# A change to a kernel

A Trainium2 kernel in raw Bass. Each change is traced through the code before it is run; then its result is given, and at the end why.

## The inputs

From the reference program:

~~~python
D_MODEL = 1024
BATCH = 1
SEQ = 256
DEPTH = 2
CTX_LEN = 256
GRID_W = 64
Q_BLOCK = 128
ROPE_THETA = 10000.0
EPS = 1e-6
MLA_HEADS = 6
MLA_Q_RANK = 256
MLA_KV_RANK = 128
MLA_NOPE = 64
MLA_ROPE = 32
MLA_V = 64
MLA_WIDTH = MLA_HEADS * MLA_V
GQA_HEADS = 6
GQA_KV_HEADS = 2
GQA_HEAD_DIM = 64
GQA_WIDTH = GQA_HEADS * GQA_HEAD_DIM
CONV_CH = 256
CONV_K = 31
MIX_WIDTH = MLA_WIDTH + GQA_WIDTH + CONV_CH
L_MLA_KV = 0
L_MLA_KR = L_MLA_KV + MLA_KV_RANK
L_GQA_K = L_MLA_KR + MLA_ROPE
L_GQA_V = L_GQA_K + GQA_KV_HEADS * GQA_HEAD_DIM
KV_COLS = L_GQA_V + GQA_KV_HEADS * GQA_HEAD_DIM
OFF_MLA_Q = 0
OFF_KV = OFF_MLA_Q + MLA_Q_RANK
OFF_GQA_Q = OFF_KV + KV_COLS
OFF_CONV = OFF_GQA_Q + GQA_WIDTH
OFF_GATE = OFF_CONV + 2 * CONV_CH
IN_COLS = OFF_GATE + MIX_WIDTH
N_MIXERS = 3
DA_HEADS = 8
DA_HEAD_DIM = 64
DA_V_DIM = 2 * DA_HEAD_DIM
ROPE_F = DA_HEAD_DIM // 4
FN_GROUPS = 8
FN_GROUP_DIM = D_MODEL // FN_GROUPS
HY_ORDER = 2
HY_EMB = 33
HY_BANDS = (HY_EMB - 1) // 2
def setup_inputs(seed=0):
    out = dict(first_inputs(seed))
    for name, value in second_inputs(seed + 1).items():
        if name != "x":
            out[name + "_2"] = value
    return out
def setup_inputs(seed=0):
    import zlib
    import numpy as np
    out = dict(_drawn_inputs(seed))
    spreads = {}
    factors = {'ctx': 3.001,
     'norm_w': 5.288,
     'b_mod': 4.539,
     'mla_q_norm': 7.526,
     'mla_kv_norm': 8.0,
     'gqa_q_norm': 8.0,
     'gqa_k_norm': 8.0,
     'conv_dw_b': 8.0,
     'conv_ln_w': 8.0,
     'conv_ln_b': 8.0,
     'conv_pw_b': 8.0,
     'norm1_g_2': 8.0,
     'norm2_g_2': 3.69,
     'attn_lq1_2': 5.543,
     'attn_lk1_2': 8.0,
     'attn_subln_g_2': 8.0,
     'fnet_b_o_2': 7.095,
     'final_g_2': 2.839}
    for name, (base, spread) in spreads.items():
        noise = np.random.default_rng([zlib.crc32(name.encode()), seed]).standard_normal(out[name].shape)
        drawn = base * np.exp(spread * noise) if base else spread * noise
        out[name] = __import__('jax').numpy.asarray(drawn.astype(out[name].dtype))
    for name, factor in factors.items():
        out[name] = (out[name] * factor).astype(out[name].dtype)
    return out
~~~

## The kernel

This version passes the check below. Parts that the changes do not touch are left out, as marked.

~~~python
from contextlib import ExitStack
import math
import numpy as np
import concourse.bass as bass
from concourse import mybir
F32 = mybir.dt.float32
F32R = mybir.dt.float32r
I32 = mybir.dt.int32
U32 = mybir.dt.uint32
ALU = mybir.AluOpType
ACT = mybir.ActivationFunctionType
AX_X = mybir.AxisListType.X
P = 128
D = 1024
KT = D // P
LAT = 256
# ... lines 17 to 31 left out
EXPERTS = 8
SLOTS = 96
GROUPS = SLOTS // 32
OVER = 5
# ... lines 36 to 38 left out
RING = 4
FRONT_RING = 3
MOE_RING = 8
# ... lines 42 to 52 left out
FILL = [[(0, 2), (1, 0), (1, 1)], [(1, 2), (2, 0), (2, 1)], [(2, 4), (2, 5), (3, 0), (3, 1), (3, 2)]]
NORM_FILL = {2: [(2, 2)], 3: [(2, 3)], 4: [(3, 3)], 5: [(3, 4)], 6: [(3, 5)]}
# ... lines 55 to 108 left out
def weight_chunks(a):
    def cols(w, c0, c1):
        return [(w[:, c0:c1].rearrange("(k p) n -> p k n", p=P), c1 - c0, 0)]
    def mods(parts):
        out = []
        for m, part in parts:
            w = (a["w_mod"][0], a["w_mod"][1], a["ada_w_2"][0], a["ada_w_2"][1])[m]
            out += [(f"mod{m}.{c}", cols(w, 512 * c, 512 * c + 512)) for c in (2 * part, 2 * part + 1)]
        return out
# ... lines 118 to 127 left out
    qkv = [(f"qkv{c}", cols(a["attn_w_qkv_2"][0], 512 * c, 512 * c + 512)) for c in range(6)]
    wo = [(f"wo{c}", cols(a["attn_w_o_2"][0], 512 * c, 512 * c + 512)) for c in range(2)]
    ff = []
    for c in range(FF_CHUNKS):
        ff.append((f"w1.{c}", cols(a["ff_w1_2"][0], 512 * c, 512 * c + 512)))
        ff.append((f"w3.{c}", cols(a["ff_w3_2"][0], 512 * c, 512 * c + 512)))
# ... lines 134 to 140 stand in the diff
    chunks = weight_chunks(a)
    index = {}
    for i, (name, _) in enumerate(chunks):
        index.setdefault(name, []).append(i)
# ... lines 145 to 151 stand in the diff
    used_last[FRONT_RING] = front
    for i in range(front, len(chunks)):
        slots.append(min(used_last, key=used_last.get))
        used_last[slots[i]] = use_rank(i)
    landed_at, earlier, total, loads = [], [], [0] * RING, [0] * RING
    for i, (_, parts) in enumerate(chunks):
        earlier.append(loads[slots[i]])
        loads[slots[i]] += 1
        total[slots[i]] += 16 * len(parts)
        landed_at.append(total[slots[i]])
    moe_slots = list(range(RING, LATE_SLOT)) + sorted(used_last, key=used_last.get) + [LATE_SLOT]
    with ExitStack() as ctx:
        def sb(name, shape, dt=F32):
            return ctx.enter_context(nc.sbuf_tensor(name, shape, dt))
        def sem(name):
            return ctx.enter_context(nc.semaphore(name))
        S_SCRATCH = 21400
        with ExitStack() as under:
            ring, H, modrow, scratch = [under.enter_context(nc.sbuf_tensor(name, shape, F32)) for name, shape in (
                ("ring", [P, RING * SLOT]), ("H", [P, KT, TOK]), ("modrow", [P, 2, 512]), ("scratch", [P, S_SCRATCH]))]
            X = under.enter_context(nc.sbuf_tensor("X", [P, KT, TOK], F32))
        ring_r, H_r, modrow_r, scratch_r = [sb(name, shape, F32R) for name, shape in (
            ("ring_r", [P, RING * SLOT]), ("H_r", [P, KT * TOK]), ("modrow_r", [P, KT, P]), ("scratch_r", [P, S_SCRATCH]))]
# ... lines 175 to 217 left out
        UP = view(14848, 2, 2, ROW)
# ... lines 219 to 245 left out
        FF_SUM = sb("ff_sum", [P, 3, LAT])
# ... lines 247 to 254 left out
        M0 = (MOE_RING - RING) * SLOT
        H2T = view(M0, 2, D)
        HIDDEN_T = [view(M0 + 2048 + 1536 * i, GROUPS, (4, 3)[i] * P) for i in range(2)]
        ROUTED = view(M0 + 2048, 512)
        flat = "p k t -> p (k t)"
        SIL = H[:, :, :].rearrange(flat)[:, 0:1536].rearrange("p (n c) -> p n c", n=GROUPS)
        HIDDEN = H[:, :, :].rearrange(flat)[:, 1536:3072].rearrange("p (n c) -> p n c", n=GROUPS)
        QUARTER = H[:, :, :].rearrange(flat)[:, 3072:3328]
        HE = modrow[:, :, :].rearrange("p a n -> p (a n)")[:, 0:KT * SLOTS].rearrange("p (k s) -> p k s", k=KT)
        slot_gate = sb("slot_gate", [P, 1])
        slot_next = sb("slot_next", [P, 2])
        slot_row = sb("slot_row", [P, 1], I32)
        result_row = sb("result_row", [P, 1], I32)
        PICK = sb("pick", [P, 2, SLOTS])
        OF_SLOT = sb("of_slot", [P, 2, 3])
        RESULT = H2T[:, 1, :]
        result_rows = nc.dram_tensor("result_rows", (1 + 2 * LAT, D), F32).ap()
# ... lines 272 to 277 stand in the diff
        R0 = M0 + 2048 + 1536 + 1152
        LG = view(R0, 2, 8)
        MX = view(R0 + 16, 2, 8)
# ... lines 281 to 292 left out
        SELR = view(R0 + 170, OVER)
        LISTF = view(R0 + 176, 32)
        OF_EXPERT = sb("of_expert", [P, 2, EXPERTS, 2])
        GW, RESULT_ROWS = OF_EXPERT[:, :, :, 0], OF_EXPERT[:, :, :, 1]
        IXU = sb("IXU", [P, 2, 8], U32)
        LIST = sb("LIST", [1, 32], I32)
        L_PASSES, L_EXTRA, L_OFFSET = 14, 15, 16
        bank = [ctx.enter_context(nc.psum_tensor(f"bank{b}", [P, 512], F32)) for b in range(8)]
        ident = tab[:, T_ID:T_ID + P]
        ones = tab[:, T_ONES:T_ONES + P]
        rot = tab[:, T_ROT:T_ROT + P]
        rot32 = tab[64:96, T_ROT32:T_ROT32 + 32]
        cos, sin = tab[:, T_COS:T_COS + LAT], tab[:, T_SIN:T_SIN + LAT]
# ... lines 306 to 308 left out
        silu_bank = sem("silu_bank")
        silu_done = sem("silu_done")
        mult_bank = sem("mult_bank")
        mult_done = sem("mult_done")
        turned = sem("turned")
        tokens_ready = sem("tokens_ready")
        tokens_taken = sem("tokens_taken")
        select_ready = sem("select_ready")
        select_taken = sem("select_taken")
        gate_set = sem("gate_set")
        down_taken = sem("down_taken")
        quarter_ready = sem("quarter_ready")
        rows_turned = sem("rows_turned")
        weights_landed = [sem(f"weights_landed{s}") for s in range(MOE_RING)]
        weights_used = [sem(f"weights_used{s}") for s in range(MOE_RING)]
# ... lines 324 to 345 left out
        rope_ready = sem("rope_ready")
# ... lines 347 to 367 left out
        pick_ready = sem("pick_ready")
# ... lines 369 to 375 left out
        slot_rows_ready = sem("slot_rows_ready")
# ... lines 377 to 380 left out
        result_stored = sem("result_stored")
        gate_row_stored = sem("gate_row_stored")
        wide_landed = sem("wide_landed")
        chosen_landed = [sem(f"chosen_landed{tt}") for tt in range(2)]
        sum_ready = sem("sum_ready")
# ... lines 386 to 391 stand in the diff
            return TOK if l == 0 else LAT
        def streams(n):
            return [(s, s * LAT, (s + 1) * LAT) for s in range(n // LAT)]
        def attention_steps(units, fill, rope=0):
            sent = 0
            for s in range(units + 3):
# ... lines 398 to 412 left out
                if due:
                    yield "mod first", fill[sent]
# ... lines 415 to 443 left out
        WIDE = (512, 384)
# ... lines 445 to 482 left out
        HALVES1 += [(f"qkv{c}", 0, 256 * half, 256 * half + 256) for c in range(4) for half in range(2)]
        HALVES1 += [(f"qkv{c}", 0, None, half) for c in (4, 5) for half in range(2)]
        OUT1, LAYER1, QKV1 = 11, 15, 30
        WO1 = len(HALVES1)
        HALVES1 += [(f"wo{c}", 0, 256 * half, 256 * half + 256) for c in range(2) for half in range(2)]
# ... lines 488 to 502 left out
            return ring_r[:, o:o + rows * width].rearrange("p (k n) -> p k n", k=rows)
        SPLIT_BEFORE = SPLIT1 + len(FF_HALVES)
        assert len(moe_order()) == 3 * MOE_RING
# ... lines 506 to 511 stand in the diff
        def row(v):
            return v.rearrange("(a d) -> a d", a=1)
        small_loads = [(rows[r:r + src.shape[0], :], src) for r, src in (
# ... lines 515 to 517 left out
            (R_BMOD, a["b_mod"].rearrange("l (r d) -> (l r) d", d=D)),
            (R_ADA, a["ada_b_2"].rearrange("l (r d) -> (l r) d", d=D)))]
        small_loads += [(srows[r:r + src.shape[0], :], src) for r, src in (
# ... lines 521 to 536 left out
        def _(sp):
            sp.dma_start(xin[:, 0:2, :], a["x"][0].rearrange("(t p) d -> p t d", p=P)).then_inc(x_landed, 16)
            sp.dma_start(xin[:, 2:4, :], a["ctx"][0].rearrange("(t p) d -> p t d", p=P)).then_inc(x_landed, 16)
            for i, (_, parts) in enumerate(chunks):
                s = slots[i]
                if earlier[i]:
                    sp.wait_ge(weights_used[s], earlier[i])
                if s == FRONT_RING and earlier[i] == 1:
                    sp.wait_ge(hi_used, WO1)
                if i == len(FIRST) * 2 + 1:
                    sp.dma_start(tab[:, T_FRONT:T_ALL], table[:, T_FRONT:T_ALL]).then_inc(table_rest_landed, 16)
                    for dst, src in late_loads:
                        sp.dma_start(dst, src).then_inc(late_landed, 16)
                for src, width, off in parts:
                    k = src.shape[1]
                    dst = ring[:, s * SLOT + off:s * SLOT + off + k * width].rearrange("p (k n) -> p k n", k=k)
                    sp.dma_start(dst, src).then_inc(weights_landed[s], 16)
            def pass_loads(e, it):
                for c, (kind, st, q) in enumerate(moe_order()):
                    s = moe_slots[c % MOE_RING]
                    sp.wait_ge(weights_used[s], it * 3 + (used_base[s] + c // MOE_RING))
                    sp.dma_start(moe_slot(s, kind, st), moe_source(kind, e, st, q)).then_inc(weights_landed[s], 16)
            with sp.Fori(0, EXPERTS) as e:
                pass_loads(e, e)
            sp.wait_ge(list_ready, 1)
            extra = sp.value_load(LIST[0:1, L_EXTRA:L_EXTRA + 1], min_val=0, max_val=OVER)
            with sp.If(extra > 0):
                with sp.Fori(0, extra) as r:
                    expert = sp.value_load(LIST[0:1, bass.ds(r + EXPERTS, 1)], min_val=0, max_val=EXPERTS - 1)
# ... lines 566 to 569 left out
        def _(pool):
            for dst, src in small_loads[1::2]:
                pool.dma_start(dst, src).then_inc(vectors2_landed, 16)
            nc.gpsimd.memset(UP_FLAT, 0.0).then_inc(zeros_set, 1)
            pool.wait_ge(zeros_set, 1)
            pool.dma_start(token_rows[0:1, :], UP_FLAT[0:1, 0:D]).then_inc(zero_row_stored, 16)
            pool.dma_start(result_rows[0:1, :], UP_FLAT[0:1, 0:D]).then_inc(result_stored, 16)
# ... lines 577 to 582 stand in the diff
            with nc.allow_non_contiguous_dma(reason="one column of 1024 gates becomes a row"):
                pool.dma_start(gate_row.rearrange("o (k p) -> p (o k)", p=P), mod[3][:, 5 * KT:6 * KT, 0])                    .then_inc(gate_row_stored, 16)
            pool.wait_ge(gate_row_stored, 16)
            for wide, row_ in ((GATE_WIDE, gate_row), (FINAL_WIDE, a["final_g_2"].rearrange("(o n) -> o n", o=1))):
                pool.dma_start(wide, row_.broadcast_to([P, D]).rearrange("p (a c) -> p a c", c=LAT)).then_inc(wide_landed, 16)
# ... lines 588 to 606 stand in the diff
                    r = 1 + LAT * choice + P * tt
                    pool.dma_start(CHOSEN[:, tt, choice, :], result_rows[r:r + P, :]).then_inc(chosen_landed[tt], 16)
        @block.tensor
        def _(pe):
# ... lines 611 to 614 left out
            def product(out_, w, x_, first, last):
                m = nc.tensor.matmul(out_, w, x_, start=first, stop=last)
                if release and not last:
                    m.then_inc(release.pop(0), 1)
                return m
            def split_product(bk, w, both, x_hi, first, last):
                product(bk[:, :].rearrange("p (a n) -> p a n", a=2), w[0], both, first, False)
                return product(bk[:, LAT:2 * LAT], w[1], x_hi, False, last)
# ... lines 623 to 627 left out
            def group(parts, out_of, paced=None):
                b, _ = start()
                for i, (w, x_) in enumerate(parts):
                    if paced is not None:
                        pe.wait_ge(h_ready, paced + i + 1)
                    m = product(out_of(bank[b]), w, x_, i == 0, i == len(parts) - 1)
# ... lines 634 to 646 left out
            def mod_half(mp, half):
                m, part = mp
# ... lines 649 to 773 left out
            def layer1(l):
# ... lines 775 to 805 left out
                scaled = [((g_scale + i) % 8, (g_scale + i) // 8 + 1) for i in range(6)]
# ... lines 807 to 811 left out
                for i in range(1, 6):
                    pe.wait_ge(bank_taken[scaled[i][0]], scaled[i][1])
# ... lines 814 to 825 left out
                pe.wait_ge(bank_taken[scaled[0][0]], scaled[0][1])
# ... lines 827 to 838 left out
                pe.wait_ge(rope_ready, 8 * l + 5)
                score_turns, copy_turns = {}, {}
                for what, u in attention_steps((24, 12)[l], FILL[l], 3):
# ... lines 842 to 853 left out
                    if what == "scores" and u == (12, 6)[l]:
                        pe.wait_ge(rope_ready, 8 * (l + 1))
# ... lines 856 to 980 left out
            pe.wait_ge(rope_ready, 16 + 2 * DA_HEADS)
# ... lines 982 to 1116 left out
            def gather_half(half):
                for k in range(4):
                    for tt in range(2):
                        f = P * (4 * half + k)
                        last = product(bank[5 + half][:, SLOTS * k:SLOTS * k + SLOTS], H2T[:, tt, f:f + P],
                                       PICK[:, tt, :], tt == 0, tt == 1)
                last.then_inc(tokens_ready, 1)
            def select(b):
                for tt in range(2):
                    last = product(bank[b][0:SLOTS, 0:3], PICK[:, tt, :], OF_SLOT[:, tt, :], tt == 0, tt == 1)
                last.then_inc(select_ready, 1)
# ... lines 1128 to 1131 left out
            pe.sem_inc(rows_turned, 1)
            pe.wait_ge(pick_ready, 1)
# ... lines 1134 to 1141 left out
            for c, column in ((0, T_PART), (OVER, T_LIMIT)):
                nc.tensor.matmul(bank[b][0:1, c:c + OVER], tab[0:2 * EXPERTS, column:column + 1],
                                 SELR[0:2 * EXPERTS, :], start=True, stop=True)
            nc.tensor.matmul(bank[b][0:1, 2 * OVER:2 * OVER + 1], tab[0:2 * EXPERTS, T_ONES:T_ONES + 1],
                             OVR[0:2 * EXPERTS, :], start=True, stop=True).then_inc(bank_ready[b], 1)
            for g in range(t.g - 8, t.g):
# ... lines 1148 to 1154 stand in the diff
                    assert what == (kind, st, q), (what, kind, st, q)
                    s, turn = moe_slots[c % MOE_RING], c // MOE_RING
                    pe.wait_ge(weights_landed[s], j * 48 + (landed_base[s] + 16 * (turn + 1)))
                    return s, moe_slot(s, kind, st)
                def tiles(dst, own, other, w, column, last_column, first, last):
                    for g in range(GROUPS):
                        product(dst[32 * g:32 * g + 32, :], own(g), w[:, column:column + dst.shape[-1]], first, last)
                    return product(dst[P - 32:P, :], other, w[:, last_column:last_column + dst.shape[-1]], first, last)
                def up(b0, kind, st, taken, ready, before=lambda r: None, after=lambda q: None):
                    n = WIDE[st]
                    for q in range(4):
                        s, w = moe_chunk(kind, st, q)
                        for r in range(GROUPS):
                            if q == 0:
                                before(r)
                                pe.wait_ge(taken, j * 6 + (3 * st + r + 1))
                            for kl in range(2):
                                k = 2 * q + kl
                                strips = w[:, kl, :].rearrange("p (c s i) -> p s c i", s=4, i=32)
                                for strip in range(4):
                                    m = product(bank[b0 + r][32 * strip:32 * strip + 32, 0:n],
# ... lines 1176 to 1178 left out
                        if q < 3:
                            m.then_inc(weights_used[s], 1)
                        else:
                            release.append(weights_used[s])
                        after(q)
                def turn_tokens():
                    pe.wait_ge(tokens_landed, j * 16 + 16)
                    for half in range(2):
                        pe.wait_ge(silu_done, j * 6 + (7 + half))
                        for k in range(4):
                            f = P * (4 * half + k)
                            last = nc.tensor.transpose(bank[half][:, SLOTS * k:SLOTS * k + SLOTS],
                                                       GATHERED[0:SLOTS, f:f + P], ident[0:SLOTS, 0:SLOTS])
                        last.then_inc(tokens_ready, 1)
                def down(st, q):
                    s, w = moe_chunk("w2", st, q)
                    rows = (4, 3)[st]
                    hidden = HIDDEN_T[st]
                    if q == 0:
                        pe.wait_ge(turned, j * 6 + (3 * st + 6))
                    for i in range(rows):
                        first, last = (st, q, i) == (0, 0, 0), (st, q, i) == (1, 3, rows - 1)
                        def part(g):
                            return hidden[:, g, 32 * (rows * q + i):32 * (rows * q + i) + 32]
                        for r in range(GROUPS):
                            dst = bank[6 + r // 2][:, LAT * (r % 2):LAT * (r % 2) + LAT]
# ... lines 1205 to 1210 stand in the diff
                        pe.wait_ge(pick_ready, 2)
                        select(7)
                up(0, "w1", 0, silu_done, silu_bank, after=first_select if first else lambda q: None)
                pe.wait_ge(pick_ready, j + 3)
                pe.wait_ge(mult_done, j * 6 + 3)
                pe.wait_ge(select_taken, j + 1)
                select(5)
                up(3, "w3", 0, mult_done, mult_bank,
                   lambda r: pe.wait_ge(select_taken, j + 2) if r == GROUPS - 1 else None)
                up(0, "w1", 1, silu_done, silu_bank)
                pe.wait_ge(down_taken, j * 3 + 3)
                down(0, 0)
                down(0, 1)
                up(3, "w3", 1, mult_done, mult_bank)
                down(0, 2)
# ... lines 1226 to 1240 stand in the diff
        def _(act):
            t = Turns()
            chained = [0]
            counts = {"scaled": 0}
            def link(ins):
                chained[0] += 1
                ins.then_inc(act_chain, 1)
                act.wait_ge(act_chain, chained[0])
            act.dma_start(tab[:, 0:T_FRONT], table[:, 0:T_FRONT]).then_inc(table_landed, 16)
            for dst, src in small_loads[::2]:
                act.dma_start(dst, src).then_inc(vectors_landed, 16)
            def take(func, dst, src, b, n, **kw):
                act.wait_ge(bank_ready[b], n + 1)
                nc.scalar.activation(dst, src, func, **kw).then_inc(bank_taken[b], 1)
            def mix_high(k, t0, t1, b, n):
                act.wait_ge(bank_taken[b], n + 1)
                nc.scalar.activation(H_HI[:, k, t0:t1], GATE[:, k, t0:t1], ACT.Copy).then_inc(mix_hi, 1)
            def copy_and_square(dst, dsq, src, b, n):
                act.wait_ge(bank_ready[b], n + 1)
                nc.scalar.activation(dst, src, ACT.Copy)
                nc.scalar.activation(dsq, src, ACT.Square).then_inc(bank_taken[b], 1)
            def mod_step(what, mc):
                b, n = t.next()
                if what == "mod first":
                    take(ACT.Copy, modrow[:, 0, :], bank[b][:, :], b, n)
# ... lines 1266 to 1280 left out
            def norm(i, written, ahead=lambda k: None, after_seed=lambda: None, between=lambda: None):
# ... lines 1282 to 1293 left out
                if i in (1, 3):
                    for s, t0, t1 in streams(n_tok):
                        for k in range(KT):
                            if s == 0 or k < KT - 1:
                                counts["scaled"] += 1
                                act.wait_ge(scaled_ready, counts["scaled"])
# ... lines 1300 to 1306 left out
                for k in range(KT):
                    if k < KT - 1:
                        counts["scaled"] += 1
                        act.wait_ge(scaled_ready, counts["scaled"])
# ... lines 1311 to 1323 left out
            def split1(n):
# ... lines 1325 to 1329 left out
                else:
                    act.wait_ge(weights_used[FRONT_RING], 1)
                nc.scalar.activation(high1(n), raw1(n, ring), ACT.Copy).then_inc(hi_ready, 1)
            def ff_split(n):
# ... lines 1334 to 1337 left out
                nc.scalar.activation(ff_high(n), ff_half(n, ring), ACT.Copy).then_inc(hi_ready, 1)
            def hidden_high(pair):
                if pair >= 0:
                    for i in range(2 * pair, 2 * pair + 2):
                        nc.scalar.activation(HID_HI[:, i, :], HID[:, i, :], ACT.Copy).then_inc(hidden_hi_ready, 1)
            def layer1(l):
                nq = queries(l)
                first = LAYER1 * l
# ... lines 1346 to 1408 left out
                act.wait_ge(rope_ready, 8 * l + 1)
# ... lines 1410 to 1450 left out
            for s in range(2):
                nc.scalar.activation(cond[:, s, :, 2:4], vec[:, :, R_C + 2 * s:R_C + 2 * s + 2],
                                     ACT.Silu).then_inc(cond_ready, 1)
# ... lines 1454 to 1538 left out
            for n, (name, half) in enumerate(FF_HALVES[:FF_OWN]):
                if name.startswith("w1"):
                    ups_ = [t.next(), t.next()]
                    for j, (b, bn) in enumerate(ups_):
# ... lines 1543 to 1545 left out
                        nc.scalar.activation(FF_SUM[:, j, :], bank[b][:, 0:LAT], ACT.Copy).then_inc(part_ready, 1)
                    for j, (b, bn) in enumerate(ups_):
# ... lines 1548 to 1550 left out
                        nc.scalar.activation(SI2[:, j, :], FF_SUM[:, j, :], ACT.Silu).then_inc(silu_ready, 1)
                    hidden_high(n // 2 - 1)
                elif name.startswith("w3"):
                    used = [t.next(), t.next()]
                    for j, (b, bn) in enumerate(used):
                        act.wait_ge(bank_ready[b], bn + 1)
                        nc.scalar.activation(HID[:, n - 1 + j, :], bank[b][:, 0:LAT], ACT.Copy).then_inc(part_ready, 1)
# ... lines 1558 to 1573 left out
            def mixed_high(g, b, n):
                act.wait_ge(bank_taken[b], n + 1)
                nc.scalar.activation(HN_HI[:, g, :], FF_SUM[:, g % 3, :], ACT.Copy).then_inc(mixed_hi_ready, 1)
            folded = []
            for g in range(KT):
# ... lines 1579 to 1581 left out
                nc.scalar.activation(EVEN[:, g % 2, 0:FOLD], bank[b][:, 0:FOLD], ACT.Copy).then_inc(even_ready, 1)
# ... lines 1583 to 1589 left out
            take(ACT.Copy, ROUTED[:, 0:LAT], bank[b][:, 0:LAT], b, n)
            t.skip(2)
            for i in range(4):
                b, n = t.next()
                take(ACT.Copy, H2T[:, i // 2, 512 * (i % 2):512 * (i % 2) + 512], bank[b][:, :], b, n)
            for i in range(4):
                b, n = t.next()
                take(ACT.Copy, X_ROWS[:, 2 * i:2 * i + 2, :], bank[b][:, :].rearrange("p (a c) -> p a c", a=2), b, n)
# ... lines 1598 to 1600 left out
            def tokens(b0, turn):
                for half in range(2):
                    act.wait_ge(tokens_ready, turn + half)
                    nc.scalar.activation(HE[:, 4 * half:4 * half + 4, :],
                                         bank[b0 + half][:, 0:4 * SLOTS].rearrange("p (k s) -> p k s", k=4),
                                         ACT.Copy).then_inc(tokens_taken, 1)
# ... lines 1607 to 1629 stand in the diff
                nc.scalar.activation(root[:, 1, tt:tt + 1], root[:, 0, tt:tt + 1], ACT.Abs_reciprocal_sqrt,
                                     scale=1.0 / D, bias=tab[:, T_EPS:T_EPS + 1]).then_inc(seed_ready, 1)
            for tt in range(2):
                act.wait_ge(final_root, tt + 1)
                nc.scalar.activation(OUT[:, tt, 0:512], CHOSEN[:, tt, 1, 0:512], ACT.Identity,
# ... lines 1635 to 1641 left out
        def _(dve):
# ... lines 1643 to 1647 left out
            def link(ins):
                chained[0] += 1
                ins.then_inc(dve_chain, 1)
                dve.wait_ge(dve_chain, chained[0])
# ... lines 1652 to 1657 left out
            def bcast(x_, shape, axis):
                return x_.unsqueeze(axis).broadcast_to(shape)
            def mod_step(what, mc):
                if what == "mod first":
                    t.skip(1)
                    return
                m, part = mc
# ... lines 1665 to 1675 left out
            def roots(columns):
# ... lines 1677 to 1681 left out
                v.scalar_tensor_tensor(p_, bank[b][:, 0:columns], EPS, p_, ALU.add, ALU.mult).then_inc(bank_taken[b], 1)
                written(b, n)
                v.scalar_tensor_tensor(r, p_, 1.5, y, ALU.add, ALU.mult).then_inc(root_ready, 1)
            def add_squares(i, k):
# ... lines 1686 to 1689 left out
                total = v.tensor_tensor(squares(i)[:, k, 0:n_tok], squares(i)[:, k, 0:n_tok],
# ... lines 1691 to 1693 left out
                else:
                    total.then_inc(sums_ready, 1)
            def norm(i, x_written):
# ... lines 1697 to 1709 left out
                if i == 6:
                    dve.sem_inc(weights_used[LATE_SLOT], 1)
# ... lines 1712 to 1738 left out
                def low_h(k):
                    dve.wait_ge(h_hi_ready, counts["h hi"] + k + 1)
                    v.scalar_tensor_tensor(HN_LO[:, k, :], H[:, k, 0:LAT], mod[m][:, 3 * KT + k, 0:1],
                                           HN_HI[:, k, :].bitcast(F32), ALU.add, ALU.subtract).then_inc(h_ready, 1)
# ... lines 1743 to 1812 left out
            def rotate(x_, rotated, c_, s_, tmp_, b):
                if counts["rope"]:
                    dve.wait_ge(rope_ready, counts["rope"])
# ... lines 1816 to 1824 left out
            def layer1(l, x_written):
                nq = queries(l)
                ns = nq // LAT
                first = LAYER1 * l
# ... lines 1829 to 1840 left out
                def tap(j):
                    c, i = j // CONV_K, j % CONV_K
                    dst = CONV[:, c, 0:nq].rearrange("p (s t) -> p s t", s=ns)
                    src = UP[:, c, 0:ns, i:i + LAT]
# ... lines 1845 to 1896 left out
                rotate(KR[64:96, 0:LAT], bank[b][64:96, 0:LAT], cos32, sin32, ROTS[64:96, 0:LAT], b)\
                    .then_inc(rope_ready, 1)
# ... lines 1899 to 1901 left out
                v.tensor_copy(KG[64:128, 1, :], KG[0:64, 0, :]).then_inc(rope_ready, 1)
                for j in range(3):
                    b, n = ready()
                    rotate(QG[:, j, 0:LAT], bank[b][:, 0:LAT], cos, sin, ROTS[:, 0:LAT], b).then_inc(rope_ready, 1)
                for c in range(2):
                    b, n = ready()
                    written(*gate)
                    v.scalar_tensor_tensor(GATE[:, 6 + c, 0:nq], bank[b][:, 0:nq],
                                           svec[:, S_PWB + 2 * l + c:S_PWB + 2 * l + c + 1], GATE[:, 6 + c, 0:nq],
                                           ALU.add, ALU.mult).then_inc(bank_taken[b], 1)
# ... lines 1912 to 1918 left out
                for what, u in attention_steps((24, 12)[l], FILL[l], 3):
# ... lines 1920 to 1922 left out
                    if what == "rope":
                        b, n = ready()
                        rotate(QM[64:96, 2 * u:2 * u + 2, 0:LAT], bank[b][64:96, :].rearrange("p (h q) -> p h q", h=2),
                               bcast(cos32, r32, 1), bcast(sin32, r32, 1),
                               CONV[64:96, 0, :].rearrange("p (h q) -> p h q", h=2), b).then_inc(rope_ready, 1)
# ... lines 1928 to 1998 left out
            def rotations(dst, first, number):
                for h in range(first, first + number):
                    b, n = ready()
                    rotate(dst[:, h, 0:LAT], bank[b][:, 0:LAT], cos, sin, ROTS2[:, 0:LAT], b).then_inc(rope_ready, 1)
# ... lines 2003 to 2032 left out
            for what, u in attention_steps(2 * DA_HEADS, FILL[2]):
# ... lines 2034 to 2038 left out
                elif what == "scale":
# ... lines 2040 to 2045 left out
                    v.scalar_tensor_tensor(PR2[:, s, 0, :], PR2[:, s, 0, :], rinv[:, s, 0:1], PR2[:, s, 1, :],
                                           ALU.mult, ALU.add).then_inc(prob_ready, 1)
# ... lines 2048 to 2092 left out
            for s in range(RING, LATE_SLOT):
                dve.sem_inc(weights_used[s], 1)
# ... lines 2095 to 2140 left out
            v.tensor_tensor(MASK[:, :, 0:EXPERTS], OH1, OH2, ALU.add).then_inc(mask_ready, 1)
            dve.wait_ge(mask_ready, 1)
            link(v.tensor_scalar(NMSK, MASK[:, :, 0:EXPERTS], -FAR, FAR, ALU.mult, ALU.add))
            for tt in range(2):
                b, n = ready()
                last = v.tensor_tensor(POSM[:, tt, :], bank[b][:, 0:EXPERTS], NMSK[:, tt, :], ALU.add)
                last.then_inc(bank_taken[b], 1)
                written(b, n)
            for tt in range(2):
                last = v.tensor_scalar(PICK[:, tt, :], iota[:, 0:SLOTS], POSM[:, tt, 0:1], None, ALU.is_equal)
            last.then_inc(pick_ready, 1)
# ... lines 2152 to 2155 left out
            link(v.tensor_scalar(G2, EXD, 1.0, None, ALU.add))
            link(v.reciprocal(G1, G2))
            link(v.tensor_tensor(G2, EXD, G1, ALU.mult))
            for tt in range(2):
                last = v.tensor_scalar(GW[:, tt, :], OH1[:, tt, :], G1[:, tt:tt + 1], None, ALU.mult)
            link(last)
            for tt in range(2):
                last = v.scalar_tensor_tensor(GW[:, tt, :], OH2[:, tt, :], G2[:, tt:tt + 1], GW[:, tt, :],
                                              ALU.mult, ALU.add)
            for tt in range(2):
                last = v.tensor_scalar(RESULT_ROWS[:, tt, :], OH2[:, tt, :], float(LAT),
                                       tab[:, T_ROW + tt:T_ROW + tt + 1], ALU.mult, ALU.add)
            v.tensor_copy(OF_SLOT[:, :, 2], tab[:, T_ROW:T_ROW + 2])
            link(last)
            v.tensor_copy(OF_SLOT[:, :, 0:2], OF_EXPERT[:, :, 0, :]).then_inc(pick_ready, 1)
# ... lines 2171 to 2173 left out
            v.tensor_scalar(SELR[0:2 * EXPERTS, :], iota[0:2 * EXPERTS, 0:OVER], RNK[0:2 * EXPERTS, :],
                            OVR[0:2 * EXPERTS, :], ALU.is_equal, ALU.mult).then_inc(sel_ready, 1)
            link(v.memset(LISTF[0:1, :], 0.0))
            v.tensor_copy(LISTF[0:1, 0:EXPERTS], iota[0:1, 0:EXPERTS])
            b, n = ready()
            v.tensor_copy(LISTF[0:1, EXPERTS:EXPERTS + OVER], bank[b][0:1, 0:OVER])
            v.tensor_copy(LISTF[0:1, L_OFFSET + EXPERTS:L_OFFSET + EXPERTS + OVER], bank[b][0:1, OVER:2 * OVER])
            v.tensor_scalar(LISTF[0:1, L_PASSES:L_PASSES + 1], bank[b][0:1, 2 * OVER:2 * OVER + 1], float(EXPERTS), None,
                            ALU.add)
            v.tensor_copy(LISTF[0:1, L_EXTRA:L_EXTRA + 1], bank[b][0:1, 2 * OVER:2 * OVER + 1])\
                .then_inc(bank_taken[b], 1)
            written(b, n)
            v.tensor_copy(LIST[:, :], LISTF[0:1, :]).then_inc(list_ready, 1)
            dve.wait_ge(select_ready, 1)
            v.tensor_copy(slot_next[0:SLOTS, :], bank[7][0:SLOTS, 0:2]).then_inc(select_taken, 1)
# ... lines 2189 to 2198 stand in the diff
                off = dve.value_load(LIST[0:1, bass.ds(j + (L_OFFSET + 1), 1)], min_val=0, max_val=2 * SLOTS)
                for tt in range(2):
                    v.tensor_scalar(PICK[:, tt, :], tab[:, bass.ds(off + T_IOTA, SLOTS)], POSM[:, tt, bass.ds(e, 1)], None,
# ... lines 2202 to 2237 stand in the diff
                mean, y, p_, r = (root[:, i, tt:tt + 1] for i in range(4))
                link(v.scalar_tensor_tensor(p_, y, -0.5 / D, y, ALU.mult, ALU.mult))
                link(v.scalar_tensor_tensor(p_, mean, D * EPS, p_, ALU.add, ALU.mult))
                v.scalar_tensor_tensor(r, p_, 1.5, y, ALU.add, ALU.mult).then_inc(final_root, 1)
                dve.wait_ge(final_root, tt + 1)
                v.tensor_scalar(OUT[:, tt, 512:D], CHOSEN[:, tt, 1, 512:D], r, None, ALU.mult)\
# ... lines 2244 to 2252 left out
def kernel(**inputs):
# ... lines 2254 to 2263 left out
    out = nc.dram_tensor("out_0", (1, LAT, D), F32, kind="ExternalOutput").ap()
    build(nc, aps, table, out)
    r = run(nc, [arrays], core_ids=[0])
    return r.results[0]["out_0"]
~~~

## The check

Each version is built for the chip and then run in the instruction-level simulator with its race detector on. The run must end, and the outputs must be finite and agree with the reference within bounds. A version can fail by a data race, a semaphore race, a deadlock, NaN or inf, wrong values, a read of memory that it has not written, or a refusal by the build. The simulator fills memory that was never written with NaN and refuses most reads of bytes that still belong to an earlier tile.

## Change 1, to the kernel above

~~~diff
--- before.py
+++ after.py
@@ -134,7 +134,7 @@
     ff += [(f"w2.{m}", cols(a["ff_w2_2"][0], P * m, P * m + P)) for m in range(KT)]
     fo = [(f"fo{c}", cols(a["fnet_w_o_2"][0], 512 * c, 512 * c + 512)) for c in range(2)]
     return (mods(FIRST) + inner0 + mods(FILL[0]) + out0 + inner1 + mods(FILL[1]) + out1
-            + mods(NORM_FILL[2]) + mods(NORM_FILL[3]) + qkv + mods(FILL[2][:4]) + wo + mods(FILL[2][4:])
+            + mods(NORM_FILL[2]) + mods(NORM_FILL[3]) + qkv + mods(FILL[2]) + wo
             + mods(NORM_FILL[4]) + ff
             + fo[:1] + mods(NORM_FILL[5]) + fo[1:] + mods(NORM_FILL[6]))
 def build(nc, a, table, out, dumps=None):
@@ -145,7 +145,7 @@
     front = index["qkv5"][0] + 1
     def use_rank(i):
         name = chunks[i][0]
-        behind = FILL[2][-1] if name.startswith("wo") else NORM_FILL[5][-1] if name == "fo0" else None
+        behind = NORM_FILL[5][-1] if name == "fo0" else None
         return i if behind is None else index[f"mod{behind[0]}.{2 * behind[1] + 1}"][0] + 0.5 + i / 1000
     slots = list(range(RING)) + [(i - RING) % FRONT_RING for i in range(RING, front)]
     used_last = {slots[i]: i for i in range(front)}
@@ -272,6 +272,8 @@
         X_ROWS = X[:, :, LAT:TOK]
         GATE_WIDE, FINAL_WIDE = X[:, 0:4, 0:LAT], X[:, 4:8, 0:LAT]
         CHOSEN = view(4096, 2, 2, D)
+        CHOSEN_SLOT = RING + 1
+        PICK_ROWS = FF_SUM[:, 0, :]
         GATHERED = H2T[:, 0, :]
         gate_row = nc.dram_tensor("gate_row", (1, D), F32).ap()
         token_rows = nc.dram_tensor("token_rows", (1 + LAT, D), F32).ap()
@@ -386,6 +388,10 @@
         final_root = sem("final_root")
         final_ready = sem("final_ready")
         final_rest_ready = sem("final_rest_ready")
+        rows_zeroed = sem("rows_zeroed")
+        picks_turned = sem("picks_turned")
+        picks_ready = sem("picks_ready")
+        combined = sem("combined")
         stored = sem("stored")
         block = ctx.enter_context(nc.Block())
         def queries(l):
@@ -506,6 +512,7 @@
         LAST_SLOT = moe_slots[(len(moe_order()) - 1) % MOE_RING]
         used_base = loads + [1] * (MOE_RING - RING)
         landed_base = total + [0] * (MOE_RING - RING)
+        COMBINED = (4, 5, 2, 3)
         def pass_done(j):
             return weights_used[LAST_SLOT], j * 3 + (used_base[LAST_SLOT] + 3)
         OUT = view(0, 2, D)
@@ -577,6 +584,10 @@
             pool.wait_ge(zero_row_stored, 16)
             pool.wait_ge(result_stored, 16)
             nc.gpsimd.memset(UP_FLAT, 0.0).then_inc(pads_clear, 1)
+            pool.wait_ge(rope_ready, 1)
+            for i in range(2 * LAT // P):
+                pool.dma_start(result_rows[1 + P * i:1 + P * i + P, :], token_rows[0:1, :].broadcast_to([P, D]))\
+                    .then_inc(rows_zeroed, 16)
             pool.wait_ge(rows_turned, 1)
             for tt in range(2):
                 pool.dma_start(token_rows[1 + P * tt:1 + P * tt + P, :], H2T[:, tt, :]).then_inc(rows_stored, 16)
@@ -588,19 +599,24 @@
             pool.wait_ge(rows_stored, 32)
             pool.wait_ge(list_ready, 1)
             passes = pool.value_load(LIST[0:1, L_PASSES:L_PASSES + 1], min_val=EXPERTS, max_val=EXPERTS + OVER)
-            with pool.Fori(0, passes) as j:
+            pool.wait_ge(rows_zeroed, 16 * (2 * LAT // P))
+            def gather_tokens(j):
                 pool.wait_ge(slot_rows_ready, j + 1)
                 pool.sem_inc(row_turn, 1)
                 pool.indirect_dma_start(GATHERED[0:SLOTS, :], None, token_rows[:, :],
                                         bass.IndirectOffsetOnAxis(ap=slot_row[0:SLOTS, 0:1], axis=0))\
                     .then_inc(tokens_landed, 16)
+            with pool.Fori(0, passes - 1) as j:
+                gather_tokens(j)
                 pool.wait_ge(down_taken, j * 3 + 6)
                 pool.sem_inc(row_turn, 1)
                 pool.indirect_dma_start(result_rows[:, :],
                                         bass.IndirectOffsetOnAxis(ap=result_row[0:SLOTS, 0:1], axis=0),
                                         RESULT[0:SLOTS, :], None)\
                     .then_inc(result_stored, 16)
-            pool.wait_ge(result_stored, passes * 16 + 16)
+            gather_tokens(passes - 1)
+            pool.wait_ge(result_stored, passes * 16)
+            pool.wait_ge(weights_used[CHOSEN_SLOT], passes * 3 + used_base[CHOSEN_SLOT])
             pool.sem_inc(row_turn, 1)
             for tt in range(2):
                 for choice in range(2):
@@ -1148,7 +1164,7 @@
                 pe.wait_ge(bank_taken[g % 8], g // 8 + 1)
             for primed in (silu_done, turned, down_taken):
                 pe.sem_inc(primed, 3)
-            def expert_pass(j, first=False):
+            def expert_pass(j, first=False, may_end=False):
                 order = iter(enumerate(moe_order()))
                 def moe_chunk(kind, st, q):
                     c, what = next(order)
@@ -1205,6 +1221,18 @@
                             m = tiles(dst, part, part(r), w[:, i, :], LAT * r, LAT * GROUPS, first and r != 1,
                                       last and r != 0)
                     m.then_inc(weights_used[s], 1)
+                def turn_picks():
+                    for tt in range(2):
+                        last = nc.tensor.transpose(bank[2][0:SLOTS, P * tt:P * tt + P], PICK[:, tt, :], ident)
+                    last.then_inc(picks_turned, 1)
+                def combine():
+                    pe.wait_ge(picks_ready, j + 1)
+                    for half in range(2):
+                        pe.wait_ge(down_taken, j * 3 + (4 + 2 * half))
+                        for tt in range(2):
+                            product(bank[COMBINED[2 * half + tt]][:, :],
+                                    PICK_ROWS[0:SLOTS, P * tt:P * tt + P], RESULT[0:SLOTS, 512 * half:512 * half + 512],
+                                    True, True).then_inc(combined, 1)
                 pe.wait_ge(tokens_taken, j * 2 + 2)
                 def first_select(q):
                     if q == 0:
@@ -1226,15 +1254,19 @@
                 down(0, 3)
                 turn_tokens()
                 for q in range(4):
+                    if q == 3 and may_end:
+                        turn_picks()
                     down(1, q)
                 assert not release
+                if may_end:
+                    combine()
             for e in range(EXPERTS):
-                expert_pass(e, e == 0)
+                expert_pass(e, e == 0, e == EXPERTS - 1)
             pe.wait_ge(list_ready, 1)
             extra = pe.value_load(LIST[0:1, L_EXTRA:L_EXTRA + 1], min_val=0, max_val=OVER)
             with pe.If(extra > 0):
                 with pe.Fori(0, extra) as r:
-                    expert_pass(r + EXPERTS)
+                    expert_pass(r + EXPERTS, may_end=True)
                 pe.nop()
             turn_log["pe"] = t.g
         @block.scalar
@@ -1607,23 +1639,32 @@
             tokens(5, 1)
             act.wait_ge(list_ready, 1)
             passes = act.value_load(LIST[0:1, L_PASSES:L_PASSES + 1], min_val=EXPERTS, max_val=EXPERTS + OVER)
-            with act.Fori(0, passes) as j:
-                def silu(st):
-                    for r in range(GROUPS):
-                        act.wait_ge(silu_bank, j * 6 + (3 * st + r + 1))
-                        act.wait_ge(mult_done, j * 6 + (3 * st + r + 1))
-                        nc.scalar.activation(SIL[:, r, 0:WIDE[st]], bank[r][:, 0:WIDE[st]], ACT.Silu)\
-                            .then_inc(silu_done, 1)
-                silu(0)
-                silu(1)
-                tokens(0, j * 2 + 3)
+            def silu(j, st):
+                for r in range(GROUPS):
+                    act.wait_ge(silu_bank, j * 6 + (3 * st + r + 1))
+                    act.wait_ge(mult_done, j * 6 + (3 * st + r + 1))
+                    nc.scalar.activation(SIL[:, r, 0:WIDE[st]], bank[r][:, 0:WIDE[st]], ACT.Silu)\
+                        .then_inc(silu_done, 1)
+            def quarters(j):
                 act.wait_ge(*pass_done(j))
                 for r in range(GROUPS):
                     nc.scalar.activation(QUARTER[32 * r:32 * r + 32, :],
                                          bank[6 + r // 2][P - 32:P, LAT * (r % 2):LAT * (r % 2) + LAT],
                                          ACT.Copy).then_inc(quarter_ready, 1)
+            with act.Fori(0, passes - 1) as j:
+                silu(j, 0)
+                silu(j, 1)
+                tokens(0, j * 2 + 3)
+                act.sem_inc(picks_ready, 1)
+                quarters(j)
+            silu(passes - 1, 0)
+            silu(passes - 1, 1)
+            tokens(0, passes * 2 + 1)
+            act.wait_ge(picks_turned, passes - (EXPERTS - 1))
+            nc.scalar.activation(PICK_ROWS[0:SLOTS, :], bank[2][0:SLOTS, 0:2 * P], ACT.Copy).then_inc(picks_ready, 1)
+            quarters(passes - 1)
             for tt in range(2):
-                act.wait_ge(sum_ready, tt + 1)
+                act.wait_ge(sum_ready, 3 + tt)
                 nc.scalar.activation(OUT[:, tt, :], CHOSEN[:, tt, 0, :], ACT.Square, accum_out=root[:, 0, tt:tt + 1])\
                     .then_inc(squares_ready, 1)
                 act.wait_ge(squares_ready, KT * 7 + tt + 1)
@@ -2189,10 +2230,38 @@
             dve.sem_inc(mult_done, 3)
             dve.wait_ge(list_ready, 1)
             passes = dve.value_load(LIST[0:1, L_PASSES:L_PASSES + 1], min_val=EXPERTS, max_val=EXPERTS + OVER)
-            with dve.Fori(0, passes) as j:
+            def set_gate(j):
                 dve.wait_ge(select_taken, j + 1)
                 dve.wait_ge(down_taken, j * 3 + 3)
                 v.tensor_copy(slot_gate[0:SLOTS, :], slot_next[0:SLOTS, 0:1]).then_inc(gate_set, 1)
+            def select_next(j):
+                dve.wait_ge(select_ready, j + 2)
+                v.tensor_copy(slot_row[0:SLOTS, :], bank[5][0:SLOTS, 2:3]).then_inc(slot_rows_ready, 1)
+                v.tensor_copy(slot_next[0:SLOTS, :], bank[5][0:SLOTS, 0:2]).then_inc(select_taken, 1)
+            def multiply(j):
+                for st in range(2):
+                    for r in range(GROUPS):
+                        dve.wait_ge(mult_bank, j * 6 + (3 * st + r + 1))
+                        dve.wait_ge(silu_done, j * 6 + (3 * st + r + 4))
+                        dve.wait_ge(turned, j * 6 + (3 * st + r + 1))
+                        v.tensor_tensor(HIDDEN[:, r, 0:WIDE[st]], SIL[:, r, 0:WIDE[st]], bank[3 + r][:, 0:WIDE[st]],
+                                        ALU.mult).then_inc(mult_done, 1)
+                        dve.wait_ge(mult_done, j * 6 + (3 * st + r + 4))
+                        v.transpose(HIDDEN_T[st][:, r, :], HIDDEN[:, r, 0:WIDE[st]]).then_inc(turned, 1)
+            def result(c, n, src):
+                v.scalar_tensor_tensor(RESULT[0:SLOTS, LAT * c:LAT * (c + n)].rearrange("p (a c) -> p a c", a=n),
+                                       src.rearrange("p (a c) -> p a c", a=n), slot_gate[0:SLOTS, 0:1],
+                                       GATE_WIDE[0:SLOTS, c:c + n, :], ALU.mult, ALU.mult).then_inc(down_taken, 1)
+            def results(j):
+                dve.wait_ge(gate_set, j + 1)
+                dve.wait_ge(*pass_done(j))
+                dve.wait_ge(wide_landed, 32)
+                result(0, 2, bank[6][0:SLOTS, :])
+                result(2, 1, bank[7][0:SLOTS, 0:LAT])
+                dve.wait_ge(quarter_ready, j * 3 + 3)
+                result(3, 1, QUARTER[0:SLOTS, :])
+            with dve.Fori(0, passes - 1) as j:
+                set_gate(j)
                 dve.wait_ge(result_stored, j * 16 + 16)
                 v.tensor_copy(result_row[0:SLOTS, :], slot_next[0:SLOTS, 1:2])
                 e = dve.value_load(LIST[0:1, bass.ds(j + 1, 1)], min_val=0, max_val=EXPERTS - 1)
@@ -2202,36 +2271,31 @@
                                     ALU.is_equal)
                 v.tensor_copy(OF_SLOT[:, :, 0:2], OF_EXPERT[:, :, bass.ds(e, 1), :].rearrange("p t e c -> p t (e c)"))\
                     .then_inc(pick_ready, 1)
-                dve.wait_ge(select_ready, j + 2)
-                v.tensor_copy(slot_row[0:SLOTS, :], bank[5][0:SLOTS, 2:3]).then_inc(slot_rows_ready, 1)
-                v.tensor_copy(slot_next[0:SLOTS, :], bank[5][0:SLOTS, 0:2]).then_inc(select_taken, 1)
-                for st in range(2):
-                    for r in range(GROUPS):
-                        dve.wait_ge(mult_bank, j * 6 + (3 * st + r + 1))
-                        dve.wait_ge(silu_done, j * 6 + (3 * st + r + 4))
-                        dve.wait_ge(turned, j * 6 + (3 * st + r + 1))
-                        v.tensor_tensor(HIDDEN[:, r, 0:WIDE[st]], SIL[:, r, 0:WIDE[st]], bank[3 + r][:, 0:WIDE[st]],
-                                        ALU.mult).then_inc(mult_done, 1)
-                        dve.wait_ge(mult_done, j * 6 + (3 * st + r + 4))
-                        v.transpose(HIDDEN_T[st][:, r, :], HIDDEN[:, r, 0:WIDE[st]]).then_inc(turned, 1)
-                def result(c, n, src):
-                    v.scalar_tensor_tensor(RESULT[0:SLOTS, LAT * c:LAT * (c + n)].rearrange("p (a c) -> p a c", a=n),
-                                           src.rearrange("p (a c) -> p a c", a=n), slot_gate[0:SLOTS, 0:1],
-                                           GATE_WIDE[0:SLOTS, c:c + n, :], ALU.mult, ALU.mult).then_inc(down_taken, 1)
-                dve.wait_ge(gate_set, j + 1)
-                dve.wait_ge(*pass_done(j))
-                dve.wait_ge(wide_landed, 32)
-                result(0, 2, bank[6][0:SLOTS, :])
-                result(2, 1, bank[7][0:SLOTS, 0:LAT])
-                dve.wait_ge(quarter_ready, j * 3 + 3)
-                result(3, 1, QUARTER[0:SLOTS, :])
+                select_next(j)
+                multiply(j)
+                results(j)
+            end = passes - 1
+            set_gate(end)
+            dve.sem_inc(pick_ready, 1)
+            select_next(end)
+            multiply(end)
             wide = "p (a c) -> p a c"
             for tt in range(2):
+                total, other = (CHOSEN[:, tt, i, :].rearrange(wide, a=4) for i in range(2))
+                dve.wait_ge(chosen_landed[tt], 32)
+                link(v.tensor_tensor(total, total, other, ALU.add))
+                link(v.tensor_tensor(total, total, X_ROWS[:, 4 * tt:4 * tt + 4, :], ALU.add))
+            dve.wait_ge(result_stored, passes * 16)
+            results(end)
+            for half in range(2):
+                for tt in range(2):
+                    part = CHOSEN[:, tt, 0, 512 * half:512 * half + 512]
+                    i = 2 * half + tt
+                    dve.wait_ge(combined, passes * 4 - (4 * EXPERTS - 1 - i))
+                    v.tensor_tensor(part, part, bank[COMBINED[i]][:, :], ALU.add).then_inc(sum_ready, 1)
+            for tt in range(2):
                 total, scaled = (CHOSEN[:, tt, i, :].rearrange(wide, a=4) for i in range(2))
-                dve.wait_ge(chosen_landed[tt], 32)
-                link(v.tensor_tensor(total, total, scaled, ALU.add))
-                v.tensor_tensor(total, total, X_ROWS[:, 4 * tt:4 * tt + 4, :], ALU.add).then_inc(sum_ready, 1)
-                dve.wait_ge(sum_ready, tt + 1)
+                dve.wait_ge(sum_ready, 3 + tt)
                 v.tensor_tensor(scaled, total, FINAL_WIDE, ALU.mult).then_inc(moe_added, 1)
             for tt in range(2):
                 dve.wait_ge(seed_ready, counts["roots"] + tt + 1)
~~~

### Trace

1. The hunks in order.
 - `weight_chunks`: the two `wo` chunks now load after all five `FILL[2]` mods.
 - `use_rank`: the `wo` exception goes.
 - New names: `CHOSEN_SLOT = RING + 1`, `PICK_ROWS = FF_SUM[:, 0, :]`.
 - Four semaphores: `rows_zeroed`, `picks_turned`, `picks_ready`, `combined`.
 - `COMBINED = (4, 5, 2, 3)`: PSUM banks.
 - Pool: zeroes `result_rows` 1..512, peels the last gather, drops the last scatter, and loads `CHOSEN` earlier.
 - PE: `turn_picks` into bank 2, and `combine` into banks 4, 5, 2, 3, in passes 7 and up.
 - ACT: last pass peeled, with a copy of bank 2 to `PICK_ROWS`.
 - DVE: last pass peeled; `CHOSEN` sums move before `results(end)`, and four PSUM adds follow; `sum_ready` waits become `3 + tt`.

2. Load order. The old rank placed `wo` behind `FILL[2][-1]`, so its use came after mod (3,2). For `wo` the new load order is the use order, and `slots`, `earlier`, `landed_at` and `moe_slots` are all computed from it. `FILL[2]` gives ten chunks. With four slots in rotation, `wo0` waits for a slot freed by a chunk about four places earlier, in mod (3,1), not for itself. The lines that split `wo` on ACT are left out. The fourth load after `front` is a mod both before and after, so the `hi_used` wait at `FRONT_RING` falls on the same kind of chunk. No cycle shows.

3. Zeroing. Is the source written? `zero_row_stored` >= 16 precedes it on Pool, and `token_rows[0:1, :]` holds zeros. Rows are 1 + 128i for i = 0..3, so 1..512 of 513. The source repeats, which the Trainium skill's DMA page allows; the destination names each row once. Four DMAs give 64, and Pool waits for 64 before any scatter and before reading `CHOSEN`. Later writes to `token_rows` start at row 1. The `rope_ready` wait needs nothing from Pool beyond the small loads (`vectors2_landed`) and `pads_clear`, both issued earlier.

4. Pool counts, passes = 8. `result_stored` starts at 16 and seven scatters give 128 = `passes * 16`. With 9 passes: 16 + 128 = 144. `gather_tokens(7)` waits `slot_rows_ready` 8, and `select_next` runs 8 times. Every scatter j waits `down_taken` j*3+6, primed with 3 plus 3 per pass. These close.

5. Is `CHOSEN` free when loaded? `CHOSEN` is scratch 4096..8191. The front part of scratch holds slots 4..7, since `M0 = (MOE_RING - RING) * SLOT`; a chunk of 8 x 512 gives SLOT 4096, so `CHOSEN` is slot 5. The definition of `moe_slot` is left out, but the layout agrees. Slot 5 has `used_base` 1 and three uses a pass, so the wait `passes * 3 + 1` is 25 at 8 passes. If slot 5 is second in `moe_slots`, its uses are c = 1, 9, 17; c = 17 is w3 stage 1 q 3, whose release is attached to a later product. That needs DVE through `turned`, `mult_done`, `select_taken`, `pick_ready` and `down_taken`, all of which DVE gives before it waits on `chosen_landed`. No cycle. SP has no load beyond the last pass.

6. `pick_ready` in the peeled pass. Initial 2, plus one for each looped pass: 2 + 7 = 9; `dve.sem_inc(pick_ready, 1)` makes 10, and PE waits `j + 3` = 10 at j = 7. `PICK` was written in pass 6 for the entry `LIST[7]`, so it is the last expert's selection. `OF_SLOT` also stays. `select_ready` is 9 = j + 2; `select_taken` becomes 9, which `up(3, ...)` awaits. The duplicate selection overwrites `slot_next` only after `set_gate(end)` has copied the gate on the same queue, and the new values go unused afterwards.

7. Bank 2 at `turn_picks`. ACT's `silu` of stage 1 row 2 reads bank 2, while `turn_tokens` awaits only `silu_done` j*6+8, one short. Is this a collision? `down(1, 0)` waits `turned` j*6+9. The sixth transpose follows DVE's wait on `silu_done` j*6+9. `turn_picks` comes at q = 3, later, so the bank is free. The transposes are fp32 [128, 96] to [96, 128], with a 128 x 128 identity, into columns 0..127 and 128..255. They are legal.

8. `PICK` against the next DVE write, if pass 7 is not last. DVE rewrites it in pass 8, if that is not the last either, after `results(7)` waited `pass_done(7)`. That increment is on the last product of `down(1, 3)`, after the transposes. The Trainium skill's TensorE page says matmuls complete in program order. Closed.

9. ACT copy. `picks_turned` is 1 after pass 7; the wait is passes - 7 = 1 at 8 passes and 2 at 9. `tokens(0, passes * 2 + 1)` equals j*2+3 at j = passes - 1. `picks_ready`: seven loop increments plus the activation's make 8 = j + 1. With 9 passes, pass 7's `sem_inc` supplies 8, so PE passes on stale `PICK_ROWS`, and pass 8's copy supplies 9. Could the final copy overwrite what pass 7's `combine` still reads? It waits for pass 8's `turn_picks`, behind that combine on PE. The stale bytes were written before, as part of `FF_SUM`, so they are not unwritten, and those products are discarded.

10. `combine` banks. Banks 4, 5 and 3 were last read by DVE in stage 1, covered by `turned`; bank 5's select read precedes `select_taken`. Bank 2 is read by ACT's copy, covered by `picks_ready`. Until DVE's adds, DVE and ACT read banks 6 and 7 only. In a non-final pass, the next `select(5)` and `up` start afresh with first flags. Operands: K = 96, M = 128, N = 512 fp32, one bank each. `last` is True, so no release is taken in `product`.

11. `RESULT` columns. Half 0 needs 0..511, written by `result(0, 2, ...)`, at j*3+4. Half 1 needs the other two, at j*3+6. Overwriting in the next pass waits `pass_done` of that pass, behind the combine. In the final pass `dve.wait_ge(result_stored, passes * 16)` stands before `results(end)`, so the last scatter has read it.

12. DVE adds. The wait is passes*4 - (31 - i): at 8 it is 1..4, at 9 it is 5..8, past pass 7's four. Banks and halves match PE's `2 * half + tt`. The linked sums in `CHOSEN[:, tt, 0]` are complete before the adds. `sum_ready` reaches 3 at half 1, tt 0 and 4 at tt 1, so waits `3 + tt` cover both halves. `OUT` lies in slot 4, written by ACT only after these, which follow all PE reads.

13. Values. Each token's two choices land in rows, zero if handled by the last pass; the one-hot product adds gate times expert output to its token. Empty slots have zero rows in `PICK_ROWS`, and `RESULT` there is finite. In the overflow case only the true last pass goes unscattered. The sum equals the former one.

14. Space and limits: no new SBUF tensor appears. Four semaphores are added; the total cannot be formed because some declarations are left out. Loop counts `passes - 1` are 7 to 12.

15. No fault follows. The riskiest access is PE's write of bank 2 in `turn_picks`, closed by `pe.wait_ge(turned, j * 6 + (3 * st + 6))`; next is the early `CHOSEN` load, closed by the wait on `weights_used[CHOSEN_SLOT]`. The unseen `wo` splitting and `moe_slot` leave a small doubt. The forecast is a pass.

Verdict before the run: it passes the check (chance of passing: 83 in 100).

### Result

The version failed with a data race.

~~~text
RaceCondition: Single-core race (core 0)
WRITE(slot_next) without proper synchronization with prior op READ(slot_next) which is DVE instruction #1429, but this WRITE is only synchronized with DVE instructions through #1428.
Prior Instruction I-18720 : DVE TensorCopy wait:S[down_taken]>=R[DVE_tmp_18717] out=[dt.float32@slot_gate_set:[[1, 96], [1, 1]]] in=[dt.float32@slot_next_set:[[2, 96], [1, 1]]]  update:S[gate_set]++1
Current Instruction I-18726 : DVE TensorCopy out=[dt.float32@slot_next_set:[[2, 96], [1, 2]]] in=[dt.float32@bank5_set:[[512, 96], [1, 2]]]  update:S[select_taken]++1
~~~

## Why change 1 failed

Another version passed the same check. Against the failing version (the hunks that bear on the fault; 10 others are left out):

~~~diff
--- before.py
+++ after.py
@@ -2274,8 +2275,8 @@
                 select_next(j)
                 multiply(j)
                 results(j)
-            end = passes - 1
             set_gate(end)
+            dve.wait_ge(gate_set, end + 1)
             dve.sem_inc(pick_ready, 1)
             select_next(end)
             multiply(end)
~~~

The race is in DVE's peeled last pass. `set_gate(end)` reads `slot_next` in `v.tensor_copy(slot_gate[0:SLOTS, :], slot_next[0:SLOTS, 0:1]).then_inc(gate_set, 1)` (I-18720). `select_next(end)` then writes `slot_next` from `bank[5]` (I-18726). The only wait between them is `select_ready`, and its chain starts at `dve.sem_inc(pick_ready, 1)`. That increment hangs on no copy, so it does not prove that the gate copy has finished; the message puts the write behind DVE instructions only through #1428, while the read is #1429. The first wait on `gate_set` is in `results(end)`, after the write.

In the loop, the same two lines were protected by the `OF_SLOT` copy with `.then_inc(pick_ready, 1)`. PE waits for it before `select(5)`, so `select_ready` carries the completion of a DVE copy behind the gate copy.

The repair's `dve.wait_ge(gate_set, end + 1)` makes DVE wait for the read's own completion, which is a real cure. The printed hunk also drops `end = passes - 1`; the lines that must set `end` instead are in the hunks left out, so they cannot be checked here.

The deciding rule comes from the message: issue order between two DVE compute instructions does not count as synchronization. Whether a chip is harmed is unclear. The Trainium skill's VectorE page measures stale read-after-write and says one intervening operation removes it, but says nothing of a write after a read; here a `slot_row` copy lies between, so harm seems unlikely (not run).

The trace in hindsight. Step 6 went wrong. It closed the overwrite with "overwrites `slot_next` only after `set_gate(end)` has copied the gate on the same queue", which takes queue order for completion. It also passed the replacement of a copy's increment by `dve.sem_inc(pick_ready, 1)` on its count alone: 10 is the right value, but the event behind it had changed.

The printed code showed it. The gate copy's own increment is on `gate_set`, and its only wait stood in `results(end)`. In the removed path, `pick_ready` was attached to the `OF_SLOT` copy, after the gate copy; in the peeled path it is attached to nothing. Following `select_ready` back through PE's `pe.wait_ge(pick_ready, j + 3)` would have ended at that bare increment.

Step 15 then ranked bank 2 and the early `CHOSEN` load as the riskiest accesses and left out `slot_next`. The recounts in steps 4, 9 and 12 hold.

To carry over. When a peeled iteration replaces an increment attached to an engine instruction by a bare `sem_inc`, check each later access that relied on the old increment for the completion of earlier work, same-engine write-after-read pairs included; a matching semaphore count does not restore that order.
